# A change to a kernel

A Trainium2 kernel in raw Bass. Each change is traced through the code before it is run; then its result is given, and at the end why.

## The inputs

From the reference program:

~~~python
D_MODEL = 1024
BATCH = 1
SEQ = 1024
DEPTH = 2
DEC_BATCH = 1
DEC_SEQ = 64
PAST_LEN = 128
CHUNK = 64
D_CONV = D_MODEL
CONV_W = 3
RET_HEADS = 4
RET_DK = D_MODEL // 8
RET_DV = D_MODEL // 4
D_QK = RET_HEADS * RET_DK
D_RV = RET_HEADS * RET_DV
IN_SIZES = (D_CONV, D_CONV, D_CONV, D_CONV, D_QK, D_QK, D_RV, D_RV, D_MODEL, D_MODEL)
D_IN = sum(IN_SIZES)
ROPE_BASE = 10000.0
EPS = 1e-6
kernel_name = "gated_shortconv_retention_stream_step"
_drawn_inputs = setup_inputs
def setup_inputs(seed: int = 0) -> dict:
    key = jax.random.key(seed)
    ks = jax.random.split(key, 12)
    f32 = jnp.float32
    x_prompt = jax.random.normal(ks[0], (BATCH, SEQ, D_MODEL), f32)
    x_sample = jax.random.normal(ks[1], (DEC_BATCH, DEC_SEQ, D_MODEL), f32)
    state_conv = jax.random.normal(ks[2], (DEPTH, DEC_BATCH, CONV_W - 1, D_CONV), f32)
    state_ret = 0.5 * jax.random.normal(ks[3], (DEPTH, DEC_BATCH, RET_HEADS, RET_DK, RET_DV), f32)
    norm_g = 1.0 + 0.02 * jax.random.normal(ks[4], (DEPTH, D_MODEL), f32)
    w_in = jax.random.normal(ks[5], (DEPTH, D_MODEL, D_IN), f32) * D_MODEL ** -0.5
    conv_w = jax.random.normal(ks[6], (DEPTH, CONV_W, D_CONV), f32) * CONV_W ** -0.5
    w_a = jax.random.normal(ks[7], (DEPTH, D_CONV, D_MODEL), f32) * D_CONV ** -0.5
    w_r = jax.random.normal(ks[8], (DEPTH, D_RV, D_MODEL), f32) * D_RV ** -0.5
    w_o = jax.random.normal(ks[9], (DEPTH, D_MODEL, D_MODEL), f32) * D_MODEL ** -0.5
    final_g = 1.0 + 0.02 * jax.random.normal(ks[10], (D_MODEL,), f32)
    return {"x_prompt": x_prompt, "x_sample": x_sample, "state_conv": state_conv,
            "state_ret": state_ret, "norm_g": norm_g, "w_in": w_in, "conv_w": conv_w,
            "w_a": w_a, "w_r": w_r, "w_o": w_o, "final_g": final_g}
def setup_inputs(seed=0):
    import zlib
    import numpy as np
    out = dict(_drawn_inputs(seed))
    spreads = {}
    factors = {}
    for name, (base, spread) in spreads.items():
        noise = np.random.default_rng([zlib.crc32(name.encode()), seed]).standard_normal(out[name].shape)
        drawn = base * np.exp(spread * noise) if base else spread * noise
        out[name] = __import__('jax').numpy.asarray(drawn.astype(out[name].dtype))
    for name, factor in factors.items():
        out[name] = (out[name] * factor).astype(out[name].dtype)
    return out
~~~

## The kernel

This version passes the check below. Parts that the changes do not touch are left out, as marked.

~~~python
import concourse.bass as bass
from concourse import mybir
from contextlib import ExitStack
F32 = mybir.dt.float32
F32R = mybir.dt.float32r
ALU = mybir.AluOpType
ACT = mybir.ActivationFunctionType
ds = bass.ds
P = 128
D = 1024
KT = D // P
SEQ, DEC, PAST = 1024, 64, 128
LAYERS = 2
HEADS, DK, DV = 4, 128, 256
CHUNK = 128
NCH = SEQ // CHUNK
GAP = SEQ
SAMP = SEQ + 2
TAIL = SAMP + DEC
COLS = TAIL + 2
BANK = 512
THIRD = COLS // 3
EPS = 1e-6
OPEN = 1
HC, B_, C_, ZA, Q_, K_, V_, ZR, GA, GR = 0, 1024, 2048, 3072, 4096, 4608, 5120, 6144, 7168, 8192
WL = 96
UL = 120
BL = 52
W_GR, W_A, W_AG, W_O = 32, 40, 72, 88
U_GR, U_A, U_AG, U_O = 56, 64, 96, 112
MASK, KDEC, KDECS, OA_, OB_, G128, G64 = 0, 128, 129, 130, 131, 132, 133
NHC = 134
PG, PW, PF, PS = 0, 16, 64, 72
NPAR = 104
def build(nc, x_prompt, x_sample, state_conv, state_ret, norm_g, w_in, conv_w, w_a, w_r, w_o, final_g,
          rope_c, head_c, ident_c, y_prompt, y_sample, conv_p, ret_p, conv_s, ret_s, x_keep):
    with ExitStack() as ctx:
# ... lines 38 to 40 left out
        def place(name, shape, dtype, offset=None):
            n = 4
            for s in shape[1:]:
                n *= s
            if dtype == mybir.dt.bfloat16:
                n //= 2
            if offset is None:
                offset = at[0]
                at[0] += (n + 31) // 32 * 32
            return nc.alloc_sbuf_tensor_at(name, shape, dtype, offset=base + offset), (offset + n + 31) // 32 * 32
        TILE = COLS * 4
        act_hi, _ = place("act_hi", [P, KT, COLS], F32R)
        act_lo, _ = place("act_lo", [P, KT, COLS], F32R)
        y_rows, _ = place("y_rows", [P, NCH + 1, D], F32, offset=0)
        row_squares, _ = place("row_squares", [P, NCH + 1, D], mybir.dt.bfloat16, offset=0)
        r_at = at[0]
        r, _ = place("r", [P, KT, COLS], F32)
        x_rows, _ = place("x_rows", [P, NCH, D], F32, offset=r_at)
        area = at[0]
        at[0] += 2 * KT * TILE
# ... lines 61 to 78 stand in the diff
            junk.append(t)
            e = e2 if c < 3 else e
        assert e <= area + 2 * KT * TILE
        w_raw = [place(f"w_raw{s}", [P, D], F32)[0] for s in range(2)]
        w_hi = [place(f"w_hi{s}", [P, D], F32R)[0] for s in range(2)]
        w_lo = [place(f"w_lo{s}", [P, D], F32R)[0] for s in range(2)]
        T0, _ = place("T0", [P, COLS], F32)
        t1_at = at[0]
        U, _ = place("U", [P, COLS + 4], F32)
        par_rows, _ = place("par_rows", [P, P], F32, offset=t1_at + 64)
        T1 = U[:, 2:2 + COLS]
        ident, _ = place("ident", [P, P + 2], F32)
        ones, _ = place("ones", [P, P], F32)
        par, _ = place("par", [P, NPAR], F32)
        hc, _ = place("hc", [P, NHC], F32)
        conv_keep, _ = place("conv_keep", [P, 2, 2, KT], F32)
        sums, _ = place("sums", [P, 9], F32)
        means, _ = place("means", [P, 9], F32)
        power, _ = place("power", [P, 9], F32)
        rstds, _ = place("rstds", [P, 9], F32)
        neg_half, _ = place("neg_half", [P, 9], F32)
        zero, _ = place("zero", [P, 1], F32)
        assert at[0] <= nc.sbuf_usable_end - base, (at[0], nc.sbuf_usable_end - base)
        I = ident[:, 2:2 + P]
        ps = ctx.enter_context(nc.psum_tensor("ps", [P, 8, BANK], F32))
        psf = ps[:, :, :].rearrange("p b n -> p (b n)")
# ... lines 105 to 108 left out
        small = psf[:, 6 * BANK:8 * BANK]
        small_k = small.rearrange("p (c n) -> p c n", n=CHUNK)
# ... lines 111 to 116 left out
        def sem(name):
            return ctx.enter_context(nc.semaphore(name))
# ... lines 119 to 124 left out
        params_ready = sem("params_ready")
        rows_turned = sem("rows_turned")
        rows_squared = sem("rows_squared")
        u_cleared = sem("u_cleared")
        x_cols_act = sem("x_cols_act")
        x_cols_dve = sem("x_cols_dve")
        weights_loaded = [sem(f"weights_loaded{s}") for s in range(2)]
        weights_hi = sem("weights_hi")
        weights_split = sem("weights_split")
        weights_started = sem("weights_started")
        unit_done = sem("unit_done")
        slot_read = [sem(f"slot_read{s}") for s in range(2)]
        small_done = sem("small_done")
        small_read = sem("small_read")
        ssq_cleared = sem("ssq_cleared")
        squared = sem("squared")
        ssq_added = sem("ssq_added")
        norm_summed = sem("norm_summed")
        mean_ready = sem("mean_ready")
        norm_power = sem("norm_power")
        diag_ready = sem("diag_ready")
# ... lines 146 to 154 stand in the diff
        state_loaded = sem("state_loaded")
# ... lines 156 to 161 stand in the diff
        sample_state = sem("sample_state")
        o_squared = sem("o_squared")
        o_mean = sem("o_mean")
        o_power = sem("o_power")
        o_rstd = sem("o_rstd")
        sample_copied = sem("sample_copied")
# ... lines 168 to 173 stand in the diff
        u_ready = sem("u_ready")
        conv_first = sem("conv_first")
        conv_second = sem("conv_second")
        conv_third = sem("conv_third")
# ... lines 178 to 197 left out
        def _(sp):
# ... lines 199 to 211 left out
            def loads_head(l, h, j0=0):
                wb, _, _ = head_bases(l, h)
                order = [K_ + h * DK, Q_ + h * DK, V_ + h * DV, V_ + h * DV + P, ZR + h * DV, ZR + h * DV + P]
                first = isinstance(h, int)
                if not first:
                    order[2:2] = [None, None]
                for j, col in enumerate(order):
                    if j < j0:
                        continue
# ... lines 221 to 235 stand in the diff
                for j in range(2):
                    load(l * WL + W_GR - 2 + j, j, w_in_at(l, GR + j * P), KT)
                for half in range(2):
                    load(l * WL + W_GR + half, half, w_r_at(l, HEADS - 1, half), 2)
                with sp.Fori(1, KT // 2) as i:
# ... lines 241 to 245 left out
                with sp.Fori(0, KT) as m:
                    sp.wait_ge(weights_split, l * WL + W_AG + m * 2)
                    load(0, 0, w_in_at(l, GA + m * P), KT, first=True)
                    load(0, 1, w_a[l, :, ds(m * P, P)].rearrange("(k p) n -> p k n", p=P), KT, first=True)
                for j in range(2):
                    load(l * WL + W_O + j, j, w_o[l, :, j * P:(j + 1) * P].rearrange("(k p) n -> p k n", p=P), KT)
# ... lines 252 to 258 stand in the diff
                    for row in range(2):
                        sp.dma_start(conv_p[l, 0, row].rearrange("(k p) -> p k", p=P), conv_keep[:, 0, row, :]).then_inc(conv_stored, 16)
                        sp.dma_start(conv_s[l, 0, row].rearrange("(k p) -> p k", p=P), conv_keep[:, 1, row, :]).then_inc(conv_stored, 16)
                with sp.Fori(1, KT // 2) as i:
                    for j in range(2):
                        load(l * WL + W_O + i * 2 + j, j, w_o[l, :, ds(i * (2 * P) + j * P, P)].rearrange("(k p) n -> p k n", p=P), KT)
                if l < LAYERS - 1:
                    for j, col in enumerate((K_, Q_)):
                        load((l + 1) * WL + j, j, w_in_at(l + 1, col), KT)
# ... lines 268 to 274 stand in the diff
                    sp.dma_start(y_prompt[0, c * P:(c + 1) * P, :], y_rows[:, c, :]).then_inc(y_stored, 16)
                else:
                    sp.dma_start(y_sample[0], y_rows[0:DEC, c, :]).then_inc(y_stored, 16)
            sp.wait_ge(y_stored, 16 * (NCH + 1))
            sp.wait_ge(conv_stored, 64 * LAYERS + OPEN)
            sp.wait_ge(states_stored, 32 * HEADS * LAYERS + OPEN)
        @block.gpsimd
        def _(pool):
            nc.gpsimd.memset(ones[:, :], 1.0).then_inc(ones_set, 1)
# ... lines 284 to 295 stand in the diff
                                        ALU.subtract).then_inc(weights_split, 1)
            def norm_rstd(k):
                pool.wait_ge(mean_ready, k + 1)
                nc.gpsimd.tensor_tensor(power[:, :], means[:, :], neg_half[:, :], ALU.pow).then_inc(norm_power, 1)
# ... lines 300 to 303 left out
            def head(l, h):
                wb, _, _ = head_bases(l, h)
                w2 = l * (WL // 2) + (0 if isinstance(h, int) else h * 4 - 1)
                first = isinstance(h, int)
# ... lines 308 to 313 stand in the diff
                o_pow(n3 + 1, P, 0, 4)
                o_pow(n3 + 2, P, 4, 4)
# ... lines 316 to 322 stand in the diff
                split(l * WL + W_GR - 1, l * (WL // 2) + W_GR // 2 - 1, 1)
                with pool.Fori(W_GR // 2, WL // 2) as i:
                    for j in range(2):
                        split(l * WL + i * 2 + j, l * (WL // 2) + i, j)
            norm_rstd(LAYERS)
        @block.scalar
        def _(act):
            act.sem_inc(states_stored, OPEN)
            act.dma_start(par_rows[PG:PG + 16, :], norm_g.rearrange("l (k p) -> (l k) p", p=P)).then_inc(consts_loaded, 16)
# ... lines 332 to 334 left out
            for c in range(NCH + 1):
                act.wait_ge(rows_loaded[c], 16)
                _, n = chunk_cols(c)
                src = x_rows[:, c, :] if c < NCH else T0[0:DEC, 0:D]
                nc.scalar.activation(row_squares[0:n, c, :], src, ACT.Square, accum_out=sums[0:n, c:c + 1]).then_inc(rows_squared, 1)
                if c % 2 == 0:
                    act.wait_ge(rows_turned, c + 1)
# ... lines 342 to 356 stand in the diff
                for v in range(2):
                    act.wait_ge(small_read, b + v + 2 + OPEN)
                    nc.scalar.activation(o_hi[:, v, 0:SEQ], T1[:, 0:SEQ], ACT.Copy).then_inc(o_hi_ready, 1)
            def head(l, h):
                _, u2, bb = head_bases(l, h)
                first = isinstance(h, int)
                n = l * HEADS + h
                b0 = bb if first else bb + 3
                uv = 2 if first else 10
                def unit(j):
# ... lines 367 to 383 stand in the diff
                nc.scalar.activation(K[:, 0:NCH, :], small_k, ACT.Identity, scale=hc[:, KDEC:KDEC + 1]).then_inc(small_read, 1)
                for v, t in enumerate((T0[:, :], T1)):
                    unit(uv + v)
                    if v == 0:
                        act.wait_ge(roped, n * 2 + 2 + OPEN)
                    else:
                        act.wait_ge(o_split, n * 3 + OPEN)
                    nc.scalar.activation(cols(t), slot(v), ACT.Copy).then_inc(slot_read[v], 1)
                    batch(b0 + B_V0 + v)
                    nc.scalar.activation(V[:, 0:NCH, v * P:(v + 1) * P], small_k, ACT.Copy).then_inc(small_read, 1)
# ... lines 394 to 399 left out
                nc.scalar.activation(junk[0][0:DEC, :], small_v[0:DEC, 2, :], ACT.Square, accum_out=sums[0:DEC, 8:9]).then_inc(o_squared, 1)
                for g in range(2):
# ... lines 402 to 405 left out
                    if g == 0:
                        unit(uv + 3)
                        nc.scalar.activation(cols(zs[:, 1, :]), slot(1), ACT.Sigmoid).then_inc(z_gate, 1)
                act.wait_ge(sample_state, n + 1)
# ... lines 410 to 421 stand in the diff
                output_high(l * BL + BL - 3)
                for j in range(2):
                    act.wait_ge(unit_done, l * UL + U_GR - 8 + j + 1 + OPEN)
                    act.wait_ge(o_split, (l * HEADS + HEADS) * 3 + OPEN)
                    nc.scalar.activation(cols((T0[:, :], T1)[j]), slot(j), ACT.Sigmoid).then_inc(slot_read[j], 1)
                with act.Fori(1, KT // 2) as i:
                    for j in range(2):
                        act.wait_ge(unit_done, l * UL + U_GR + i * 2 + j + 1 + OPEN)
                        act.wait_ge(r_gated, l * KT + i * 2 + j + OPEN)
                        nc.scalar.activation(cols((T0[:, :], T1)[j]), slot(j), ACT.Sigmoid).then_inc(slot_read[j], 1)
                act.wait_ge(r_gated, l * KT + KT + OPEN)
                act.wait_ge(states_stored, (l + 1) * (32 * HEADS) + OPEN)
                with act.Fori(0, KT) as m:
                    t = l * KT + m
                    u2 = l * (UL // 2) + U_A // 2 + m * 2
# ... lines 437 to 443 left out
                    nc.scalar.activation(cols(T1), slot(1), ACT.Sigmoid).then_inc(a_gate, 1)
                    act.wait_ge(a_product, t + 1)
                    nc.scalar.activation(prod_hi[:, ds(m, 1), :].rearrange("p a n -> p (a n)"), T0[:, :], ACT.Copy).then_inc(a_hi_ready, 1)
                act.wait_ge(a_split, l * KT + KT + OPEN)
                def gate_a(l, m):
                    act.wait_ge(unit_done, l * UL + U_AG + m * 2 + 1 + OPEN)
                    act.wait_ge(merged, l * KT + m + OPEN)
                    nc.scalar.activation(cols(T0[:, :]), slot(0), ACT.Sigmoid).then_inc(slot_read[0], 1)
                with act.Fori(0, KT - 1) as m:
                    gate_a(l, m)
                gate_a(l, KT - 1)
# ... lines 455 to 464 stand in the diff
            for free in (small_read, slot_read[0], slot_read[1], roped, ssq_added, r_gated, a_split, merged, o_split):
                dve.sem_inc(free, OPEN)
            V_.memset(x[:, :, GAP:SAMP], 0.0).then_inc(gaps_set, 1)
            V_.memset(x[:, :, TAIL:COLS], 0.0).then_inc(gaps_set, 1)
            V_.memset(means[:, :], 1.0).then_inc(gaps_set, 1)
            for c in range(1, NCH + 1, 2):
                dve.wait_ge(rows_turned, c + 1)
                a, n = chunk_cols(c)
                V_.tensor_copy(x[:, :, a:a + n], psf[:, 3 * BANK:3 * BANK + KT * n].rearrange("p (k n) -> p k n", k=KT)).then_inc(x_cols_dve, 1)
            dve.wait_ge(rows_squared, NCH + 1)
            V_.tensor_scalar(means[:, 0:NCH], sums[:, 0:NCH], 1.0 / D, EPS, ALU.mult, ALU.add)
            V_.tensor_scalar(means[0:DEC, 8:9], sums[0:DEC, 8:9], 1.0 / D, EPS, ALU.mult, ALU.add).then_inc(mean_ready, 1)
            dve.wait_ge(params_ready, 1)
# ... lines 478 to 484 stand in the diff
                dve.wait_ge(norm_summed, l + 1)
                V_.tensor_scalar(means[:, 0:NCH], ps[:, 6, 0:NCH], 1.0 / D, EPS, ALU.mult, ALU.add)
                V_.tensor_scalar(means[0:DEC, 8:9], ps[0:DEC, 6, 8:9], 1.0 / D, EPS, ALU.mult, ALU.add).then_inc(mean_ready, 1)
            def norm_scale(l):
                dve.wait_ge(norm_power, l + 1)
                V_.tensor_tensor(T0[:, 0:SEQ].rearrange("p (c n) -> p c n", n=P), I[:, None, :].to_broadcast([P, NCH, P]),
                                 power[:, 0:NCH, None].to_broadcast([P, NCH, P]), ALU.mult)
                V_.tensor_scalar(T0[0:DEC, GAP:COLS], ident[0:DEC, 0:DEC + 4], power[0:DEC, 8:9], None, ALU.mult).then_inc(diag_ready, 1)
            def gated_output(hn, b):
                dve.wait_ge(small_done, b + 1)
                V_.tensor_tensor(T1s, o_s, zs[:, :, SAMP:TAIL], ALU.mult).then_inc(small_read, 1)
# ... lines 496 to 503 left out
            def head(l, h):
                _, u2, bb = head_bases(l, h)
                first = isinstance(h, int)
# ... lines 507 to 509 left out
                def unit(j):
                    dve.wait_ge(unit_done, u2 * 2 + j + 1 + OPEN)
                def batch(b):
                    dve.wait_ge(small_done, b + 1)
                def rotate(j, out, scale):
                    unit(j)
                    dve.wait_ge(roped, n * 2 + j + OPEN)
                    V_.tensor_scalar(cols(T0[64:128, :]), slot(j)[0:64], scale, None, ALU.mult)
                    dve.wait_ge(swapped, n * 2 + j + 1)
                    V_.scalar_tensor_tensor(cols(out[:, :]), slot(j), scale, cols(rope[:, 0, :]), ALU.mult, ALU.mult).then_inc(slot_read[j], 1)
# ... lines 520 to 526 stand in the diff
                def scan(c, last):
                    if c == 0:
                        i = V_.tensor_copy(S[:, 0, :], small_v[:, 0, :])
                    else:
                        i = V_.scalar_tensor_tensor(S[:, c, :], S[:, c - 1, :], hc[:, G128:G128 + 1], small_v[:, c % 4, :], ALU.mult, ALU.add)
                    i.then_inc(small_read if last else scanned, 1)
                def normalise(k, rows, c0, nch, src):
                    dve.wait_ge(o_squared, n * 3 + k + 1)
                    V_.tensor_scalar(means[0:rows, c0:c0 + nch], sums[0:rows, c0:c0 + nch], hc[0:rows, OA_:OA_ + 1], EPS, ALU.mult, ALU.add).then_inc(o_mean, 1)
                    dve.wait_ge(o_power, n * 3 + k + 1)
                    V_.tensor_scalar(rstds[0:rows, c0:c0 + nch], power[0:rows, c0:c0 + nch], hc[0:rows, OB_:OB_ + 1], None, ALU.mult).then_inc(o_rstd, 1)
                    dve.wait_ge(o_rstd, n * 3 + k + 1)
                    V_.tensor_tensor(V[0:rows, c0:c0 + nch, :], src, rstds[0:rows, c0:c0 + nch, None].to_broadcast([rows, nch, DV]), ALU.mult).then_inc(small_read, 1)
                dve.wait_ge(rope_loaded, l * 16 + 16)
# ... lines 541 to 549 stand in the diff
                dve.wait_ge(head_loaded, n * 16 + 16)
                V_.tensor_tensor(Pr[:, 0:NCH, :], small_k, hc[:, None, MASK:MASK + CHUNK].to_broadcast([P, NCH, CHUNK]), ALU.mult).then_inc(small_read, 1)
                batch(b0 + B_X)
                dve.wait_ge(sample_copied, n + 1)
                V_.tensor_tensor(Pr[0:DEC, NCH, 0:DEC], score_s, hc[0:DEC, MASK:MASK + DEC], ALU.mult).then_inc(small_read, 1)
                def silu(v):
                    unit(uv + 2 + v)
                    dve.wait_ge(z_gate, n * 2 + v + 1)
                    V_.tensor_tensor(cols(zs[:, v, :]), slot(v), cols(zs[:, v, :]), ALU.mult).then_inc(slot_read[v], 1)
# ... lines 559 to 571 left out
                dve.wait_ge(state_loaded, n * 16 + 16)
                V_.scalar_tensor_tensor(S[:, NCH, :], S[:, NCH + 1, :], hc[:, G64:G64 + 1], small_v[:, 0, :], ALU.mult, ALU.add).then_inc(sample_state, 1)
                normalise(0, DEC, 8, 1, small_v[0:DEC, 2:3, :])
                batch(b0 + B_OA)
                normalise(1, P, 0, 4, small_v)
                silu(1)
# ... lines 578 to 600 stand in the diff
                dve.wait_ge(slot_read[1], l * (UL // 2) + (U_GR - 8) // 2 + OPEN)
                gated_output(l * HEADS + HEADS - 1, l * BL + BL - 3)
                for w in range(KT):
                    dve.wait_ge(unit_done, l * UL + U_GR - 6 + w + 1 + OPEN)
                    V_.tensor_tensor(cols(r[:, w, :]), slot(w % 2), cols(r[:, w, :]), ALU.add).then_inc(slot_read[w % 2], 1)
                for j in range(2):
                    dve.wait_ge(slot_read[j], l * (UL // 2) + (U_GR - 8) // 2 + 5 + OPEN)
                    V_.tensor_tensor(r[:, j, :], r[:, j, :], (T0[:, :], T1)[j], ALU.mult).then_inc(r_gated, 1)
                with dve.Fori(1, KT // 2) as i:
                    for j in range(2):
                        dve.wait_ge(slot_read[j], l * (UL // 2) + U_GR // 2 + i + 1 + OPEN)
                        rm = r[:, ds(i * 2 + j, 1), :].rearrange("p a n -> p (a n)")
                        V_.tensor_tensor(rm, rm, (T0[:, :], T1)[j], ALU.mult).then_inc(r_gated, 1)
                with dve.Fori(0, KT) as m:
                    t = l * KT + m
                    u2 = l * (UL // 2) + U_A // 2 + m * 2
# ... lines 617 to 640 left out
                def merge(l, m, rm):
                    u2 = l * (UL // 2) + U_AG // 2 + m
# ... lines 643 to 656 left out
                V_.memset(T1, 0.0).then_inc(ssq_cleared, 1)
                dve.wait_ge(ssq_cleared, l + 1)
                for g in range(4):
                    dve.wait_ge(x_loaded[g], l * 16 + 16)
                    for j in range(2):
# ... lines 662 to 668 stand in the diff
            for c in range(NCH + 1):
                dve.wait_ge(y_turned, c + 1)
                n = P if c < NCH else DEC
                a = 3 * BANK * (c % 2)
                V_.scalar_tensor_tensor(y_rows[0:n, c, :], psf[0:n, a:a + D], power[0:n, c:c + 1], g_rows[0:n, :],
                                        ALU.mult, ALU.mult).then_inc(y_read, 1)
        @block.tensor
        def _(pe):
            mm = nc.tensor.matmul
            pe.sem_inc(weights_started, OPEN)
            pe.sem_inc(unit_done, OPEN)
            pe.wait_ge(ident_loaded, 16)
            for c in range(NCH + 1):
                pe.wait_ge(rows_loaded[c], 16)
                if c >= 2:
                    pe.wait_ge((x_cols_act, x_cols_dve)[c % 2], c // 2)
                _, n = chunk_cols(c)
                src = x_rows[:, c, :] if c < NCH else T0[0:DEC, 0:D]
                for k in range(KT):
                    a = 3 * BANK * (c % 2) + k * n
                    i = nc.tensor.transpose(psf[:, a:a + n], src[:, k * P:(k + 1) * P], I[0:n, 0:n])
                i.then_inc(rows_turned, 1)
# ... lines 691 to 707 stand in the diff
                for t, (w, b) in enumerate(terms):
                    for c in range(3):
# ... lines 710 to 716 stand in the diff
                    if k in between:
                        between[k]()
                    if ready is not None:
                        ready(k)
# ... lines 721 to 740 stand in the diff
                if w == 0:
                    pe.wait_ge(o_split, o_ready + OPEN)
                pe.wait_ge(slot_read[w % 2], u2 + w // 2 + OPEN)
                for k in range(2):
                    done = tile_products(w % 2, w // 4, o_hi, o_lo, k, 2, (w % 4) * P + k * 512)
                    if k == 0 and w % 4 == 0:
                        done[0].then_inc(weights_started, 1)
                done[-1].then_inc(unit_done, 1)
            def turn_output_sample(b):
                pe.wait_ge(small_read, b + OPEN)
# ... lines 751 to 761 left out
            def head(l, h):
                n0, u2, bb = head_bases(l, h)
                first = isinstance(h, int)
                n = l * HEADS + h
                b0 = bb if first else bb + 3
                n1, u1 = (n0 + 2, u2 + 1) if first else (n0 + 4, u2 + 5)
                def turn_keys():
# ... lines 769 to 773 left out
                def scores():
# ... lines 775 to 780 left out
                def turn_values(v):
                    pe.wait_ge(small_read, b0 + B_V0 + v + OPEN)
                    pe.wait_ge(slot_read[v], u1 + 1 + OPEN)
                    for c in range(NCH):
                        i = nc.tensor.transpose(small_k[:, c, :], (T0[:, :], T1)[v][:, c * CHUNK:(c + 1) * CHUNK], I)
                    i.then_inc(small_done, 1)
# ... lines 787 to 798 left out
                def sample_output():
                    pe.wait_ge(small_read, b0 + B_S + OPEN)
                    pe.wait_ge(state_loaded, n * 16 + 16)
                    mm(small_v[:, 0, :], K[0:DEC, NCH, :], V[0:DEC, NCH, :], start=True, stop=True)
                    mm(small_v[0:DEC, 2, :], Pr[0:DEC, NCH, 0:DEC], V[0:DEC, NCH, :], start=True, stop=False)
                    mm(small_v[0:DEC, 2, :], qT[:, SAMP:TAIL], S[:, NCH + 1, :], start=False, stop=True).then_inc(small_done, 1)
                def outputs(g):
                    pe.wait_ge(small_read, b0 + B_OA + g + OPEN)
                    for c in range(4 * g, 4 * g + 4):
                        i = mm(small_v[:, c % 4, :], Pr[:, c, :], V[:, c, :], start=True, stop=c == 0)
                        if c:
# ... lines 810 to 828 stand in the diff
                for j in range(2):
                    unit(l * WL + W_GR - 2 + j, l * (UL // 2) + (U_GR - 8) // 2, j,
                         between=output_batches(l * BL + BL - 3) if j == 0 else {})
                for w in range(KT):
# ... lines 833 to 843 left out
                for j in range(2):
                    unit(l * WL + W_O + j, l * (UL // 2) + U_O // 2, j,
                         ready=(lambda k: pe.wait_ge(m_split, l * KT + k + 1)) if j == 0 else None)
# ... lines 847 to 861 left out
def shape_constants(np):
    half = DK // 2
# ... lines 864 to 868 left out
    rope = np.zeros((2, P, COLS), np.float32)
# ... lines 870 to 902 left out
    args.append(nc.dram_tensor("x_keep", (P, KT, COLS), _mybir.dt.float32, kind="Internal").ap())
# ... lines 904 to 906 left out
~~~

## The check

Each version is built for the chip and then run in the instruction-level simulator with its race detector on. The run must end, and the outputs must be finite and agree with the reference within bounds. A version can fail by a data race, a semaphore race, a deadlock, NaN or inf, wrong values, a read of memory that it has not written, or a refusal by the build. The simulator fills memory that was never written with NaN and refuses most reads of bytes that still belong to an earlier tile. The race detector takes semaphore waits and drains, with what follows from them, as order. Queue order serves between TensorE's matmuls and transposes, except in the row-tile case below; on another engine it does not order a compute instruction's write after an earlier compute instruction's read, whatever the distance. It also counts as data races, when nothing orders them, two engines on one PSUM bank and 32-partition quadrant, reads included; two matmuls from different row tiles of one tiling mode into one bank and quadrant; and two Pool instructions in which different Q7 cores both read or both write the same 16 partitions, the cores being counted from each operand's start partition. A wait on an engine's compute instruction covers its earlier compute instructions. Most reads of SBUF or PSUM bytes last written under another tensor's name are refused, padding included.

## Change 1, to the kernel above

~~~diff
--- before.py
+++ after.py
@@ -61,18 +61,19 @@
         x, _ = place("x", [P, KT, COLS], F32, offset=area)
         prod_hi, e = place("prod_hi", [P, KT, COLS], F32R, offset=area)
         prod_lo, _ = place("prod_lo", [P, KT, COLS], F32R, offset=e)
-        rstd_row, _ = place("rstd_row", [P, COLS], F32, offset=area + KT * TILE)
         g_rows, _ = place("g_rows", [P, D], F32, offset=area + KT * TILE)
         o_hi, e = place("o_hi", [P, 2, COLS], F32R, offset=area)
         o_lo, e = place("o_lo", [P, 2, COLS], F32R, offset=e)
-        qT, e = place("qT", [P, COLS], F32, offset=e)
-        kT, _ = place("kT", [P, COLS], F32, offset=e)
         S, e = place("S", [P, NCH + 2, DV], F32, offset=e)
         V, e = place("V", [P, NCH + 1, DV], F32, offset=e)
         K, e = place("K", [P, NCH + 1, DK], F32, offset=e)
+        rstd_row, _ = place("rstd_row", [P, COLS], F32, offset=e)
+        assert e >= area + KT * TILE
         Pr, e = place("Pr", [P, NCH + 1, CHUNK], F32, offset=e)
+        kT, _ = place("kT", [P, COLS], F32, offset=e)
         zs, e = place("zs", [P, 2, COLS], F32, offset=e)
         rope, e = place("rope", [P, 2, COLS], F32, offset=e)
+        qT, e = place("qT", [P, COLS], F32, offset=e)
         junk = []
         for c in range(4):
             t, e2 = place(f"junk{c}", [P, DV], mybir.dt.bfloat16, offset=e if c < 3 else None)
@@ -146,9 +147,12 @@
         rstd_spread = sem("rstd_spread")
         rstd_copied = sem("rstd_copied")
         normed = sem("normed")
+        xg_hi_ready = sem("xg_hi_ready")
+        xg_ready = sem("xg_ready")
+        xg_read = sem("xg_read")
         h_hi_ready = sem("h_hi_ready")
         h_ready = sem("h_ready")
-        x_stored = sem("x_stored")
+        x_stored = [sem(f"x_stored{g}") for g in range(4)]
         x_loaded = [sem(f"x_loaded{g}") for g in range(4)]
         rope_loaded = sem("rope_loaded")
         head_loaded = sem("head_loaded")
@@ -156,6 +160,7 @@
         states_stored = sem("states_stored")
         swapped = sem("swapped")
         swapped_sin = sem("swapped_sin")
+        rotated = sem("rotated")
         roped = sem("roped")
         z_gate = sem("z_gate")
         scanned = sem("scanned")
@@ -168,6 +173,7 @@
         o_hi_ready = sem("o_hi_ready")
         o_split = sem("o_split")
         r_cleared = sem("r_cleared")
+        o_gaps_cleared = sem("o_gaps_cleared")
         r_gated = sem("r_gated")
         conv_kept = sem("conv_kept")
         conv_stored = sem("conv_stored")
@@ -221,15 +227,13 @@
                     load(wb + j, j % 2, w_r_at(l, h - 1, j - 2) if col is None else w_in_at(l, col), 2 if col is None else KT)
             for j, col in enumerate((K_, Q_)):
                 load(j, j, w_in_at(0, col), KT, first=True)
+            sp.dma_start(rope[:, :, :], rope_c.rearrange("a p n -> p a n")).then_inc(rope_loaded, 16)
             for l in range(LAYERS):
                 if l == 0:
                     sp.wait_ge(x_cols_act, 5)
                     sp.wait_ge(x_cols_dve, 4)
                     for g in range(4):
-                        sp.dma_start(x_keep[:, 2 * g:2 * g + 2, :], x[:, 2 * g:2 * g + 2, :]).then_inc(x_stored, 16)
-                sp.wait_ge(x_stored, 64 * (l + 1))
-                sp.wait_ge(h_ready, KT * (l + 1))
-                sp.dma_start(rope[:, :, :], rope_c.rearrange("a p n -> p a n")).then_inc(rope_loaded, 16)
+                        sp.dma_start(x_keep[:, 2 * g:2 * g + 2, :], x[:, 2 * g:2 * g + 2, :]).then_inc(x_stored[g], 16)
                 loads_head(l, 0, j0=2)
                 with sp.Fori(1, HEADS) as h:
                     loads_head(l, h)
@@ -252,7 +256,9 @@
                 sp.wait_ge(unit_done, l * UL + U_O + OPEN)
                 for g in range(4):
                     sp.dma_start(x[:, 2 * g:2 * g + 2, :], x_keep[:, 2 * g:2 * g + 2, :]).then_inc(x_loaded[g], 16)
-                if l == LAYERS - 1:
+                if l < LAYERS - 1:
+                    sp.dma_start(rope[:, :, :], rope_c.rearrange("a p n -> p a n")).then_inc(rope_loaded, 16)
+                else:
                     sp.dma_start(g_rows[:, :], final_g.rearrange("(a n) -> a n", a=1).to_broadcast([P, D])).then_inc(g_loaded, 16)
                 sp.wait_ge(conv_kept, KT * (l + 1))
                 with nc.allow_non_contiguous_dma(reason="two rows of 1024 from feature-major columns"):
@@ -268,7 +274,7 @@
                     for g in range(4):
                         sp.wait_ge(slot_read[0], l * (UL // 2) + U_O // 2 + g + 1 + OPEN)
                         sp.wait_ge(slot_read[1], l * (UL // 2) + U_O // 2 + g + 1 + OPEN)
-                        sp.dma_start(x_keep[:, 2 * g:2 * g + 2, :], x[:, 2 * g:2 * g + 2, :]).then_inc(x_stored, 16)
+                        sp.dma_start(x_keep[:, 2 * g:2 * g + 2, :], x[:, 2 * g:2 * g + 2, :]).then_inc(x_stored[g], 16)
             for c in range(NCH + 1):
                 sp.wait_ge(y_read, c + 1)
                 if c < NCH:
@@ -284,12 +290,9 @@
             nc.gpsimd.memset(neg_half[:, :], -0.5).then_inc(ones_set, 1)
             nc.gpsimd.memset(zero[:, :], 0.0).then_inc(ones_set, 1)
             pool.wait_ge(ones_set, 3)
-            def split(n, n2, s, units_before=None):
+            def split(n, n2, s):
                 pool.wait_ge(weights_loaded[s], n2 * 16 + 16)
-                if units_before is None:
-                    pool.wait_ge(weights_started, n + OPEN)
-                else:
-                    pool.wait_ge(unit_done, units_before + OPEN)
+                pool.wait_ge(weights_started, n + OPEN)
                 nc.gpsimd.tensor_tensor(w_hi[s][:, :], w_raw[s][:, :], zero[:, 0:1].to_broadcast([P, D]), ALU.add).then_inc(weights_hi, 1)
                 pool.wait_ge(weights_hi, n + 1)
                 nc.gpsimd.tensor_tensor(w_lo[s][:, :], w_raw[s][:, :], w_hi[s][:, :].bitcast(F32),
@@ -308,6 +311,13 @@
                 n3 = (l * HEADS + h) * 3
                 for j in range(2 if first else 1, 6 if first else 8):
                     split(wb + j, w2 + j // 2, j % 2)
+                    if first and j == 2:
+                        pool.wait_ge(xg_ready, l * KT + KT)
+                        nc.gpsimd.tensor_tensor(r[:, 0, :], zero[:, 0:1].to_broadcast([P, COLS]),
+                                                zero[:, 0:1].to_broadcast([P, COLS]), ALU.add).then_inc(r_cleared, 1)
+                        nc.gpsimd.memset(r[:, 1:KT // 2, :], 0.0).then_inc(r_cleared, 1)
+                    elif first and j == 3:
+                        nc.gpsimd.memset(r[:, KT // 2:KT, :], 0.0).then_inc(r_cleared, 1)
                 last = 6 if first else 8
                 split(wb + last, w2 + last // 2, 0)
                 o_pow(n3, DEC, 8, 1)
@@ -316,7 +326,7 @@
             with pool.Fori(0, LAYERS) as l:
                 split(l * WL, l * (WL // 2), 0)
                 norm_rstd(l)
-                split(l * WL + 1, l * (WL // 2), 1, l * UL)
+                split(l * WL + 1, l * (WL // 2), 1)
                 head(l, 0)
                 with pool.Fori(1, HEADS) as h:
                     head(l, h)
@@ -342,15 +352,18 @@
                     a, n = chunk_cols(c)
                     nc.scalar.activation(x[:, :, a:a + n], psf[:, 0:KT * n].rearrange("p (k n) -> p k n", k=KT),
                                          ACT.Copy).then_inc(x_cols_act, 1)
+            act.wait_ge(x_cols_dve, 4)
+            act.wait_ge(rows_squared, NCH + 1)
             act.wait_ge(params_turned, 1)
             nc.scalar.activation(par[:, :], ps[:, 6, 0:NPAR], ACT.Copy).then_inc(params_ready, 1)
-            def square(k8, m):
-                act.wait_ge(ssq_added, k8 + m + OPEN)
+            def square(l, m):
+                act.wait_ge(ssq_added, l * KT + m + OPEN)
                 nc.scalar.activation(T0[:, :], x[:, ds(m, 1), :].rearrange("p a n -> p (a n)"), ACT.Square).then_inc(squared, 1)
-            rstd_cols = psf[:, 3 * BANK:3 * BANK + COLS]
             def copy_rstd(k):
-                act.wait_ge(rstd_spread, k + 1)
-                nc.scalar.activation(rstd_row[:, :], rstd_cols, ACT.Copy).then_inc(rstd_copied, 1)
+                act.wait_ge(rstd_spread, k * 2 + 1)
+                nc.scalar.activation(rstd_row[:, 0:SEQ], small, ACT.Copy).then_inc(rstd_copied, 1)
+                act.wait_ge(rstd_spread, k * 2 + 2)
+                nc.scalar.activation(rstd_row[:, SEQ:COLS], ps[:, 6, 0:COLS - SEQ], ACT.Copy).then_inc(rstd_copied, 1)
             def output_high(b):
                 act.wait_ge(small_read, b + 1 + OPEN)
                 nc.scalar.activation(o_hi[:, :, SAMP:TAIL], T1s, ACT.Copy).then_inc(o_hi_ready, 1)
@@ -367,17 +380,28 @@
                     act.wait_ge(unit_done, u2 * 2 + j + 1 + OPEN)
                 def batch(b):
                     act.wait_ge(small_done, b + 1)
-                act.wait_ge(small_read, bb + OPEN)
-                act.dma_start(hc[:, :], head_c[ds(h, 1)].rearrange("a p n -> (a p) n")).then_inc(head_loaded, 16)
-                act.wait_ge(states_stored, n * 32 + OPEN)
-                act.dma_start(S[:, NCH + 1, :], state_ret[ds(l, 1), 0, ds(h, 1)].rearrange("a b p n -> (a b p) n")).then_inc(state_loaded, 16)
                 def swap(j, scale):
                     unit(j)
                     act.wait_ge(roped, n * 2 + j + OPEN)
                     nc.scalar.activation(cols(T0[0:64, :]), slot(j)[64:128], ACT.Copy, scale=scale).then_inc(swapped, 1)
+                act.wait_ge(small_read, bb + OPEN)
+                act.dma_start(hc[:, :], head_c[ds(h, 1)].rearrange("a p n -> (a p) n")).then_inc(head_loaded, 16)
+                if first:
+                    copy_rstd(l)
+                    swap(0, DK ** -0.5)
+                    for m in range(KT):
+                        act.wait_ge(normed, l * KT + m + 1)
+                        if m < KT - 1:
+                            act.wait_ge(xg_read, l * (KT - 1) + m + 1)
+                        else:
+                            unit(1)
+                        nc.scalar.activation(act_hi[:, m, :], x[:, m, :], ACT.Copy).then_inc(h_hi_ready, 1)
+                    act.wait_ge(h_ready, l * KT + KT)
+                act.wait_ge(states_stored, n * 32 + OPEN)
+                act.dma_start(S[:, NCH + 1, :], state_ret[ds(l, 1), 0, ds(h, 1)].rearrange("a b p n -> (a b p) n")).then_inc(state_loaded, 16)
                 if not first:
                     output_high(bb)
-                swap(0, DK ** -0.5)
+                    swap(0, DK ** -0.5)
                 swap(1, 1.0)
                 batch(b0 + B_KT)
                 act.wait_ge(head_loaded, n * 16 + 16)
@@ -410,12 +434,11 @@
                 act.dma_start(ret_p[ds(l, 1), 0, ds(h, 1)].rearrange("a b p n -> (a b p) n"), S[:, NCH - 1, :]).then_inc(states_stored, 16)
                 act.dma_start(ret_s[ds(l, 1), 0, ds(h, 1)].rearrange("a b p n -> (a b p) n"), S[:, NCH, :]).then_inc(states_stored, 16)
             with act.Fori(0, LAYERS) as l:
-                copy_rstd(l)
+                act.wait_ge(unit_done, l * UL + OPEN)
                 for m in range(KT):
-                    act.wait_ge(normed, l * KT + m + 1)
-                    nc.scalar.activation(act_hi[:, m, :], (T0[:, :], T1)[m % 2], ACT.Copy).then_inc(h_hi_ready, 1)
-                act.wait_ge(x_stored, l * 64 + 64)
-                act.wait_ge(h_ready, l * KT + KT)
+                    act.wait_ge(slot_read[m % 2], l * (UL // 2) + OPEN)
+                    nc.scalar.activation(act_hi[:, m, :], x[:, m, :], ACT.Identity,
+                                         scale=par[:, ds(l * KT + m + PG, 1)]).then_inc(xg_hi_ready, 1)
                 head(l, 0)
                 with act.Fori(1, HEADS) as h:
                     head(l, h)
@@ -455,10 +478,12 @@
                 for m in range(KT):
                     act.wait_ge(merged, l * KT + m + 1 + OPEN)
                     nc.scalar.activation(act_hi[:, m, :], r[:, m, :], ACT.Copy).then_inc(m_hi_ready, 1)
-                with act.Fori(0, KT // 2) as i:
+                with act.Fori(0, KT // 2 - 1) as i:
                     for j in range(2):
                         act.wait_ge(slot_read[j], l * (UL // 2) + U_O // 2 + i + 1 + OPEN)
-                        square(l * KT, i * 2 + j)
+                        square(l, i * 2 + j)
+                act.wait_ge(slot_read[0], l * (UL // 2) + UL // 2 + OPEN)
+                square(l, KT - 2)
         @block.vector
         def _(dve):
             V_ = nc.vector
@@ -478,7 +503,7 @@
             V_.memset(U[:, 0:2], 0.0).then_inc(u_cleared, 1)
             dve.wait_ge(rows_turned, NCH + 1)
             def add_squares(l, m):
-                dve.wait_ge(squared, l * KT + m + 1)
+                dve.wait_ge(squared, l * (KT - 1) + m + 1)
                 dve.wait_ge(ssq_added, l * KT + m + OPEN)
                 V_.tensor_tensor(T1, T1, T0[:, :], ALU.add).then_inc(ssq_added, 1)
             def norm_means(l):
@@ -520,7 +545,16 @@
                     dve.wait_ge(slot_read[j], u2 + 1 + OPEN)
                     V_.tensor_tensor(T0[:, :], T0[:, :], rope[:, 1, :], ALU.mult).then_inc(swapped_sin, 1)
                     dve.wait_ge(swapped_sin, n * 2 + j + 1)
-                    V_.tensor_tensor(out[:, :], out[:, :], T0[:, :], ALU.add).then_inc(roped, 1)
+                    if first:
+                        V_.tensor_tensor(out[:, :], out[:, :], T0[:, :], ALU.add).then_inc(rotated, 1)
+                        dve.wait_ge(rotated, l * 2 + j + 1)
+                        V_.tensor_tensor(out[:, :], out[:, :], rstd_row[:, :], ALU.mult).then_inc(roped, 1)
+                    else:
+                        V_.tensor_tensor(out[:, :], out[:, :], T0[:, :], ALU.add).then_inc(roped, 1)
+                def normal_tile(m):
+                    dve.wait_ge(x_stored[m // 2], l * 16 + 16)
+                    V_.scalar_tensor_tensor(x[:, m, :], x[:, m, :], par[:, ds(l * KT + m + PG, 1)], rstd_row[:, :],
+                                            ALU.mult, ALU.mult).then_inc(normed, 1)
                 def add_r(w):
                     unit(2 + w)
                     V_.tensor_tensor(cols(r[:, w, :]), slot(w % 2), cols(r[:, w, :]), ALU.add).then_inc(slot_read[w % 2], 1)
@@ -541,9 +575,26 @@
                 if not first:
                     dve.wait_ge(slot_read[1], u2 + OPEN)
                     gated_output(n - 1, bb)
-                rotate(0, kT, DK ** -0.5)
+                if first:
+                    dve.wait_ge(rstd_copied, l * 2 + 2)
+                    for m in range(3):
+                        normal_tile(m)
+                    rotate(0, kT, DK ** -0.5)
+                    for m in range(3, KT):
+                        normal_tile(m)
+                    for m in range(KT):
+                        dve.wait_ge(h_hi_ready, l * KT + m + 1)
+                        V_.tensor_tensor(act_lo[:, m, :], x[:, m, :], act_hi[:, m, :].bitcast(F32), ALU.subtract).then_inc(h_ready, 1)
+                else:
+                    rotate(0, kT, DK ** -0.5)
                 rotate(1, qT, 1.0)
-                if not first:
+                if first:
+                    dve.wait_ge(h_ready, l * KT + KT)
+                    for half in (o_hi, o_lo):
+                        V_.memset(half[:, :, GAP:SAMP].bitcast(F32), 0.0)
+                        V_.memset(half[:, :, TAIL:COLS].bitcast(F32), 0.0).then_inc(o_gaps_cleared, 1)
+                    dve.wait_ge(r_cleared, l * 3 + 3)
+                else:
                     for w in range(KT):
                         add_r(w)
                 batch(b0 + B_SC)
@@ -578,23 +629,12 @@
                 batch(b0 + B_OB)
                 normalise(2, P, 4, 4, small_v)
             with dve.Fori(0, LAYERS) as l:
-                norm_scale(l)
-                dve.wait_ge(rstd_copied, l + 1)
-                def normal_tile(m):
-                    V_.scalar_tensor_tensor((T0[:, :], T1)[m % 2], x[:, m, :], par[:, ds(l * KT + m + PG, 1)], rstd_row[:, :], ALU.mult, ALU.mult).then_inc(normed, 1)
-                normal_tile(0)
                 for m in range(KT):
-                    if m + 1 < KT:
-                        if m:
-                            dve.wait_ge(h_ready, l * KT + m)
-                        normal_tile(m + 1)
-                    dve.wait_ge(h_hi_ready, l * KT + m + 1)
-                    V_.tensor_tensor(act_lo[:, m, :], (T0[:, :], T1)[m % 2], act_hi[:, m, :].bitcast(F32), ALU.subtract).then_inc(h_ready, 1)
-                V_.memset(r[:, :, :], 0.0).then_inc(r_cleared, 1)
-                dve.wait_ge(x_stored, l * 64 + 64)
-                for half in (o_hi, o_lo):
-                    V_.memset(half[:, :, GAP:SAMP].bitcast(F32), 0.0)
-                    V_.memset(half[:, :, TAIL:COLS].bitcast(F32), 0.0).then_inc(r_cleared, 1)
+                    if m == 2:
+                        norm_scale(l)
+                    dve.wait_ge(xg_hi_ready, l * KT + m + 1)
+                    V_.scalar_tensor_tensor(act_lo[:, m, :], x[:, m, :], par[:, ds(l * KT + m + PG, 1)],
+                                            act_hi[:, m, :].bitcast(F32), ALU.mult, ALU.subtract).then_inc(xg_ready, 1)
                 head(l, 0)
                 with dve.Fori(1, HEADS) as h:
                     head(l, h)
@@ -662,7 +702,11 @@
                         m = 2 * g + j
                         dve.wait_ge(unit_done, l * UL + U_O + m + 1 + OPEN)
                         V_.tensor_tensor(cols(x[:, m, :]), slot(j), cols(x[:, m, :]), ALU.add).then_inc(slot_read[j], 1)
-                        add_squares(l, m)
+                        if m < KT - 1:
+                            add_squares(l, m)
+                dve.wait_ge(slot_read[1], l * (UL // 2) + UL // 2 + OPEN)
+                dve.wait_ge(ssq_added, l * KT + KT - 1 + OPEN)
+                V_.tensor_tensor(T0[:, :], x[:, KT - 1, :], x[:, KT - 1, :], ALU.mult).then_inc(ssq_added, 1)
                 norm_means(l)
             dve.wait_ge(norm_power, LAYERS + 1)
             dve.wait_ge(g_loaded, 16)
@@ -691,17 +735,22 @@
             pe.wait_ge(consts_loaded, 64)
             nc.tensor.transpose(ps[:, 6, 0:NPAR], par_rows[0:NPAR, :], I[0:NPAR, 0:NPAR]).then_inc(params_turned, 1)
             pe.wait_ge(ones_set, 1)
+            pe.wait_ge(params_ready, 1)
             def norm_sums(l):
                 pe.wait_ge(ssq_added, l * KT + KT + OPEN)
                 for c in range(NCH + 1):
                     a, n = chunk_cols(c)
-                    i = mm(ps[0:n, 6, c:c + 1], T1[:, a:a + n], ones[:, 0:1], start=True, stop=True)
+                    mm(ps[0:n, 6, c:c + 1], T1[:, a:a + n], ones[:, 0:1], start=True, stop=False)
+                    i = mm(ps[0:n, 6, c:c + 1], T0[:, a:a + n], ones[:, 0:1], start=False, stop=True)
                 i.then_inc(norm_summed, 1)
             def norm_spread(l):
                 pe.wait_ge(diag_ready, l + 1)
                 for c in range(NCH):
-                    mm(psf[:, 3 * BANK + c * P:3 * BANK + (c + 1) * P], ones[:, :], T0[:, c * P:(c + 1) * P], start=True, stop=True)
-                mm(psf[:, 5 * BANK:5 * BANK + DEC + 4], ones[0:DEC, :], T0[0:DEC, GAP:COLS], start=True, stop=True).then_inc(rstd_spread, 1)
+                    i = mm(small_k[:, c, :], ones[:, :], T0[:, c * P:(c + 1) * P], start=True, stop=True)
+                i.then_inc(rstd_spread, 1)
+            def norm_spread_sample(l):
+                pe.wait_ge(rstd_copied, l * 2 + 1)
+                mm(ps[:, 6, 0:COLS - SEQ], ones[0:DEC, :], T0[0:DEC, GAP:COLS], start=True, stop=True).then_inc(rstd_spread, 1)
             def tile_products(s, ws, hi, lo, k, ktiles, a):
                 terms = ((w_hi[ws], hi), (w_hi[ws], lo), (w_lo[ws], hi))
                 done = []
@@ -710,7 +759,7 @@
                         done.append(mm(ps[:, 3 * s + c, 0:THIRD], w[:, a:a + P], b[:, k, c * THIRD:(c + 1) * THIRD],
                                        start=(k == 0 and t == 0), stop=(k == ktiles - 1 and t == 2)))
                 return done
-            def unit(n, u2, s, hi=act_hi, lo=act_lo, between={}, ready=None):
+            def unit(n, u2, s, hi=act_hi, lo=act_lo, between={}, ready=None, read=None):
                 pe.wait_ge(weights_split, n + 1)
                 pe.wait_ge(slot_read[s], u2 + OPEN)
                 for k in range(KT):
@@ -721,20 +770,9 @@
                     done = tile_products(s, s, hi, lo, k, KT, k * P)
                     if k == 0:
                         done[0].then_inc(weights_started, 1)
+                    if read is not None and k < KT - 1:
+                        done[-1].then_inc(read, 1)
                 done[-1].then_inc(unit_done, 1)
-            def first_units(l):
-                for s in range(2):
-                    pe.wait_ge(weights_split, l * WL + s + 1)
-                    pe.wait_ge(rstd_copied, l + 1)
-                    pe.wait_ge(slot_read[s], l * (UL // 2) + OPEN)
-                for k in range(KT):
-                    pe.wait_ge(h_ready, l * KT + k + 1)
-                    for s in range(2):
-                        done = tile_products(s, s, act_hi, act_lo, k, KT, k * P)
-                        if k == (0, KT - 1)[s]:
-                            done[0].then_inc(weights_started, 1)
-                        if k == KT - 1:
-                            done[-1].then_inc(unit_done, 1)
             def w_r_unit(n0, u2, w, o_ready):
                 if w % 4 == 0:
                     pe.wait_ge(weights_split, n0 + w // 4 + 1)
@@ -810,19 +848,24 @@
                             i = mm(small_v[:, c % 4, :], qT[:, c * CHUNK:(c + 1) * CHUNK], S[:, c - 1, :], start=False, stop=True)
                     i.then_inc(small_done, 1)
                 if first:
-                    first_units(l)
+                    unit(n0, u2, 0, ready=lambda k: pe.wait_ge(xg_ready, l * KT + k + 1),
+                         between={3: lambda: norm_spread(l), 6: lambda: norm_spread_sample(l)})
+                    unit(n0 + 1, u2, 1, read=xg_read)
                 else:
                     unit(n0, u2, 0, between=output_batches(bb))
                     unit(n0 + 1, u2, 1)
                     for w in range(KT):
                         w_r_unit(n0 + 2, u2 + 1, w, n * 3)
-                unit(n1, u1, 0, between={5: turn_keys, 7: scores} if first else {2: turn_keys, 6: scores})
-                unit(n1 + 1, u1, 1, between={3: lambda: turn_values(0)})
+                if first:
+                    unit(n1, u1, 0, between={6: turn_keys}, ready=lambda k: pe.wait_ge(h_ready, l * KT + k + 1))
+                    unit(n1 + 1, u1, 1, between={3: scores, 6: lambda: turn_values(0)})
+                else:
+                    unit(n1, u1, 0, between={2: turn_keys, 6: scores})
+                    unit(n1 + 1, u1, 1, between={3: lambda: turn_values(0)})
                 unit(n1 + 2, u1 + 1, 0, between={2: lambda: turn_values(1), 4: sample_batch, 6: lambda: keys_by_values(0)})
                 unit(n1 + 3, u1 + 1, 1, between={0: lambda: keys_by_values(1), 2: sample_output, 4: lambda: outputs(0)})
                 outputs(1)
             with pe.Fori(0, LAYERS) as l:
-                norm_spread(l)
                 head(l, 0)
                 with pe.Fori(1, HEADS) as h:
                     head(l, h)
~~~

### Trace

1. The hunks in order.
- Placement: rstd_row moves onto Pr, kT in front of zs, qT behind rope.
- Semaphores: xg_hi_ready, xg_ready, xg_read, rotated, o_gaps_cleared; x_stored becomes four.
- SP: rope is loaded at the start and again after layer 0; the x_stored and h_ready waits go.
- Pool: split loses `units_before`; Pool clears r.
- ACT start: waits on x_cols_dve and rows_squared; copy_rstd reads banks 6 and 7 in two parts.
- ACT head and layer start: xg_hi from x with scale=par, later the normalised act_hi.
- ACT and DVE ends: seven squares on ACT, the eighth on DVE into T0.
- DVE: rstd multiplied into kT and qT, x normalised in place, act_lo written twice.
- PE: norm_sums adds T1 and T0; spreads go inside unit 0; `first_units` goes.

2. Space, offsets from area: TILE 4368. o_hi 0, o_lo 8736, S 17472, V 27712, K 36928, rstd_row and Pr 41536, kT and zs 46144 (`kT, _` does not advance e), rope 54880, qT 63616, junk from 68000 to 69536. The limit is 69888, so the assert holds. rstd_row at 41536 lies above x's end, 34944.

3. Does kT in zs[0] collide? kT's readers are PE's key and score work; the z sigmoid follows a later PE unit in the first half of each head, whose unit_done covers them. That sigmoid's own line is left out. In the other direction, rotate(0) of head h waits on unit 0, inside which PE runs output_batches, which depend on the earlier gated_output reads through small_read.

4. Rope: the first load has no earlier owner of 54880 to 63616. The second follows `sp.wait_ge(unit_done, l * UL + U_O + OPEN)`, after the prod_lo readers. DVE asks for 16, then 32; two loads give that.

5. x_keep: the removed SP wait guarded the reload. DVE now waits x_stored[0..3] in normal_tile, which leads through normed, h_ready and the units to unit_done, so the reload remains ordered. In-place x is written after each group's store and after ACT's eight xg reads, all awaited by DVE.

6. Pool: split(l*WL+1) waits weights_started at l*96+2, meaning unit l*96 has started, so the previous slot 1 user has finished. The r clearing waits xg_ready 8 or 16, after the x_rows readers of layer 0 and the r readers of the previous layer. Three increments per layer meet `l * 3 + 3`. The j=3 split needs unit n1 to start, which needs h_ready and rotate(0), both issued by DVE before the r_cleared wait. No cycle.

7. PSUM: norm_spread writes banks 6 and 7 after diag_ready, which follows DVE's read of bank 6; in layer 0 `pe.wait_ge(params_ready, 1)` covers ACT's read. The sample part waits the first copy. turn_keys comes after h_ready, which follows both copies. In norm_sums each column's two matmuls run as a pair, so a later start clears bits only of finished columns, as the Trainium skill's PSUM page describes.

8. Reuse of act_hi: for m=0..6 ACT waits xg_read l*7+m+1, raised by unit n0+1 after tile m; m=7 waits unit(1). Seven increments per layer agree. act_lo follows through h_hi_ready. swap(0) on ACT stands before this loop, so DVE's rotate(0) is fed between tiles 2 and 3; no deadlock. State loading into x tile 6 (26688 is inside 26208 to 30576) waits h_ready 8. The o gap memsets also wait it.

9. Squares: ssq_added gets seven from add_squares and one from T0, eight in all; squared is counted by KT-1. T0 is free when DVE writes it, since it waits ssq_added for the seventh. Pr over rstd_row waits for the scores batch, which needs roped.

10. The new ACT reads at layer 0. What orders par? Its writer is `nc.scalar.activation(par[:, :], ps[:, 6, 0:NPAR], ACT.Copy).then_inc(params_ready, 1)`. The very next engine instruction on ACT at run time is xg_hi with `scale=par[:, ds(l * KT + m + PG, 1)]`. Before this change ACT's printed lines did not read par.

11. The waits between, with l=0: unit_done at least 1 and slot_read[0] at least 1. Those values come from `pe.sem_inc(unit_done, OPEN)` and `dve.sem_inc(free, OPEN)`, at the start of each queue. Neither follows from params_ready. Those who wait params_ready are DVE and PE; ACT is not among them. For m=1, slot_read[1] at least 1 is the same.

12. The same question for x's sample columns, written by ACT at c=8 with x_cols_act 5. `act.wait_ge(rows_squared, NCH + 1)` covers the square of c=8, which is issued ahead of that write. x_cols_dve 4 comes from c=7. params_turned follows PE's transpose, and PE waited x_cols_act only up to 4 (c=8). So the fifth x write is also unwaited when xg m=0 reads x[:, 0, :] over all 1092 columns.

13. Does the ACT queue supply the order? The Trainium skill's VectorE page says that a result used by the next instruction on the same engine with no semaphore is read stale, and it names a ScalarE accumulator output used as the next instruction's scale. It does not measure an ordinary ACT output. The check takes waits and drains as order and grants queue order only to TensorE by name, so ACT's issue order does not order this read. The kernel elsewhere waits its own semaphores for this pattern, for instance `dve.wait_ge(o_rstd, n * 3 + k + 1)` and `pool.wait_ge(weights_hi, n + 1)`.

14. Weighing: buffers, counts and banks close. The read of par directly behind its write on ACT, with x's last chunk behind it, has nothing printed that orders it, and it is met at the first xg instruction of layer 0. Some doubt remains, since the check's text speaks outright only of a write after a read on such engines. The forecast is a data race on par or x at ScalarE.

Verdict before the run: it fails with a data race (chance of passing: 42 in 100).

### Result

The version failed with a data race.

~~~text
RaceCondition: Single-core race (core 0)
READ(x_55) without proper synchronization with prior op WRITE(x_55) which is Activation instruction #18, but this READ is only synchronized with Activation instructions through #17.
Prior Instruction I-925 : ACT Activation wait:S[rows_turned]>=9 out=[dt.float32@x_55_set+1026:[[8736, 128], [1092, 8], [1, 64]]] in=[dt.float32@ps_set:[[4096, 128], [1, 512]], 0, 1, 0] func=ActivationFunctionType.Copy  update:S[x_cols_act]++1
Current Instruction I-951 : ACT Activation out=[dt.float32r@act_hi_49_set:[[8736, 128], [1, 1092]]] in=[dt.float32@x_55_set:[[8736, 128], [1, 1092]], 0, dt.float32@par_85_set:R[Activation_tmp_949][[104, 128], [1, 1]], 0] func=ActivationFunctionType.Identity  update:S[xg_hi_ready]++1
~~~

## Trying a fix

Step 12 found it: I-925 is the sample-column write to `x`, ACT instruction #18, and I-951 is the first xg read, covered only through #17. Step 10's `par` read has the same gap. ACT waiting `params_ready` covers both, since the `par` copy follows that write.

~~~diff
--- before.py
+++ after.py
@@ -357,4 +357,5 @@
             act.wait_ge(params_turned, 1)
             nc.scalar.activation(par[:, :], ps[:, 6, 0:NPAR], ACT.Copy).then_inc(params_ready, 1)
+            act.wait_ge(params_ready, 1)
             def square(l, m):
                 act.wait_ge(ssq_added, l * KT + m + OPEN)
~~~

A wait on the `par` copy covers ACT's earlier instructions, so the fifth `x` write and `par` both precede I-951. `params_ready` rises once, before the wait, and depends on nothing later in ACT's queue, so no deadlock or count arises. In-place `x`, both `act_hi` rewrites and the T0 sums look ordered by their printed waits. The remaining risk is a later fault hidden by this early stop, perhaps touching left-out lines. Chance of passing: 80 in 100.

The patched version passed the check.

The run confirms that one wait ends the reported race and that nothing else failed the check; the patched version was not run on a chip. It cures the fault: the wait on the `par` copy orders that write and ACT's earlier `x` writes before the first xg read. No part of the change is lost.

## Why change 1 failed

The rule comes from the check: waits and drains make order, and queue order is granted between TensorE's matmuls and transposes, except in the row-tile case. Its text does not speak of a read after a write on another engine; the message shows that ACT's queue order did not serve. Before the change, ACT's `act_hi` copies read T0 and T1 after `normed`, and DVE read `x` after `rstd_copied`, a later ACT instruction.

On a chip, the Trainium skill's VectorE page reports stale same-engine reads with no semaphore, for adjacent DVE instructions and for a ScalarE accumulator used as the next scale. Here the `par` copy stands between the `x` write and its read, so harm from the named pair is unclear; the `par` read directly after its write is closer to the measured hazard.

The trace in hindsight. Steps 11 and 12 decided it. Step 10 put the unwaited `par` first, but the message lists `par` only as an operand of the reading instruction, not as the racing buffer; the patched version's single wait orders that too. Step 14's "Some doubt remains" about queue order on ACT is settled for the checker.

Step 3's words "in the first half of each head" do not fit the code, since the z units come last in each head's load order. Its conclusion does not depend on them, though it rested partly on a left-out sigmoid line.

To carry over. When a change makes an engine other than TensorE read a buffer that the same engine wrote earlier, look for a drain, or for a wait, direct or through another engine, on that write or on a later compute instruction of that engine; a wait on the instruction just before the write does not cover it.
